# A change to a kernel

A Trainium2 kernel in raw Bass. Each change is traced through the code before it is run; then its result is given, and at the end why.

## The inputs

From the reference program:

~~~python
D_MODEL = 1024
BATCH = 1
SEQ = 512
DEPTH = 1
DEC_BATCH = 1
DEC_SEQ = 64
PAST_LEN = 1024
CHUNK = 64
N_META = 16
POOL_W = D_MODEL // 2
POOL_WINDOWS = (2, 4, 8, 16)
N_POOL_GROUPS = len(POOL_WINDOWS)
POOL_GC = POOL_W // N_POOL_GROUPS
POOL_STATE = max(POOL_WINDOWS) - 1
SB_HEADS = 8
SB_HEAD_DIM = 64
ATTN_W = SB_HEADS * SB_HEAD_DIM
QBLOCK = 128
D_FF = 4 * D_MODEL
IN_W = POOL_W + 3 * ATTN_W + 2 * D_MODEL
LN_EPS = 1e-5
ALPHA = (2.0 * DEPTH) ** 0.25
BETA_INIT = (8.0 * DEPTH) ** -0.25
SB_SCALE = SB_HEAD_DIM ** -0.5
kernel_name = "hybrid_pool_stickbreak_streaming_step"
_drawn_inputs = setup_inputs
def setup_inputs(seed: int = 0) -> dict:
    key = jax.random.key(seed)
    ks = jax.random.split(key, 24)
    def nrm(k, shape, scale):
        return jax.random.normal(k, shape, jnp.float32) * scale
    return {
        "x_prompt": nrm(ks[0], (BATCH, SEQ, D_MODEL), 1.0),
        "x_sample": nrm(ks[1], (DEC_BATCH, DEC_SEQ, D_MODEL), 1.0),
        "cache_k": nrm(ks[2], (DEPTH, DEC_BATCH, PAST_LEN, SB_HEADS, SB_HEAD_DIM), 1.0),
        "cache_v": nrm(ks[3], (DEPTH, DEC_BATCH, PAST_LEN, SB_HEADS, SB_HEAD_DIM), 1.0),
        "state_pool": nrm(ks[4], (DEPTH, DEC_BATCH, POOL_STATE, POOL_W), 1.0),
        "meta": nrm(ks[5], (N_META, D_MODEL), 1.0),
        "ln_in_g": 1.0 + nrm(ks[6], (D_MODEL,), 0.05),
        "ln_in_b": nrm(ks[7], (D_MODEL,), 0.02),
        "w_in": nrm(ks[8], (DEPTH, D_MODEL, IN_W), D_MODEL ** -0.5),
        "b_in": nrm(ks[9], (DEPTH, IN_W), 0.02),
        "w_pool_grp": nrm(ks[10], (DEPTH, N_POOL_GROUPS, POOL_GC, POOL_GC), POOL_GC ** -0.5),
        "pool_scale": 1.0 + nrm(ks[11], (DEPTH, POOL_W), 0.1),
        "w_br_pool": nrm(ks[12], (DEPTH, POOL_W, D_MODEL), POOL_W ** -0.5 * BETA_INIT),
        "w_br_attn": nrm(ks[13], (DEPTH, ATTN_W, D_MODEL), ATTN_W ** -0.5 * BETA_INIT),
        "w_out": nrm(ks[14], (DEPTH, D_MODEL, D_MODEL), D_MODEL ** -0.5 * BETA_INIT),
        "b_out": nrm(ks[15], (DEPTH, D_MODEL), 0.02),
        "ln1_g": 1.0 + nrm(ks[16], (DEPTH, D_MODEL), 0.05),
        "ln1_b": nrm(ks[17], (DEPTH, D_MODEL), 0.02),
        "w_mlp1": nrm(ks[18], (DEPTH, D_MODEL, D_FF), D_MODEL ** -0.5 * BETA_INIT),
        "b_mlp1": nrm(ks[19], (DEPTH, D_FF), 0.02),
        "w_mlp2": nrm(ks[20], (DEPTH, D_FF, D_MODEL), D_FF ** -0.5 * BETA_INIT),
        "b_mlp2": nrm(ks[21], (DEPTH, D_MODEL), 0.02),
        "ln2_g": 1.0 + nrm(ks[22], (DEPTH, D_MODEL), 0.05),
        "ln2_b": nrm(ks[23], (DEPTH, D_MODEL), 0.02),
    }
def setup_inputs(seed=0):
    import zlib
    import numpy as np
    out = dict(_drawn_inputs(seed))
    spreads = {}
    factors = {'cache_k': 8.0,
     'cache_v': 3.957,
     'state_pool': 4.142,
     'ln_in_b': 2.737,
     'pool_scale': 3.919,
     'b_out': 3.435,
     'ln1_b': 2.84,
     'b_mlp1': 6.828,
     'b_mlp2': 3.356,
     'ln2_b': 2.912}
    for name, (base, spread) in spreads.items():
        noise = np.random.default_rng([zlib.crc32(name.encode()), seed]).standard_normal(out[name].shape)
        drawn = base * np.exp(spread * noise) if base else spread * noise
        out[name] = __import__('jax').numpy.asarray(drawn.astype(out[name].dtype))
    for name, factor in factors.items():
        out[name] = (out[name] * factor).astype(out[name].dtype)
    return out
~~~

## The kernel

This version passes the check below. Parts that the changes do not touch are left out, as marked.

~~~python
from contextlib import ExitStack
import concourse.bass as bass
from concourse import mybir
F32 = mybir.dt.float32
F32R = mybir.dt.float32r
BF16 = mybir.dt.bfloat16
ALU = mybir.AluOpType
ACT = mybir.ActivationFunctionType
P = 128
D_MODEL, META, SEQ, DEC, PAST = 1024, 16, 512, 64, 1024
HEADS, HD = 8, 64
ATTN_W, POOL_W, D_FF = HEADS * HD, 512, 4096
POOL_WINDOWS = (2, 4, 8, 16)
STATE = max(POOL_WINDOWS) - 1
T = META + SEQ + DEC
TA = SEQ + DEC
HT, HA = T // 2, TA // 2
KC = D_MODEL // P
# ... lines 19 to 23 left out
BANK = 512
EXP_AND_LN, SIGMOIDS, ROOTS = 6, 2, 3
UNIT = KC * P
U_K, U_Q, U_V, U_U, U_GATE, U_BR, U_OUT = 0, 4, 8, 12, 16, 32, 40
U_MLP1, U_MLP2 = (48, 80), (64, 96)
UNITS = 112
RAW, SPLIT = 4, 2
N_K, N_Q, N_U, N_GATE, N_BR, N_OUT = 0, 4, 8, 12, 28, 36
# ... lines 32 to 34 left out
V_LNIN_G, V_LNIN_B, V_LN1_G, V_LN1_B, V_LN2_G, V_LN2_B = 44, 52, 60, 68, 76, 84
# ... lines 36 to 58 left out
def encoder_step(nc, x, wstream, vecs_d, bv_d, kc_d, vc_d, state_d, wpool_d, y_out, k_out, v_out, s_out):
    with ExitStack() as ctx:
        base = 16512
        def sb(name, shape, dt, at):
            return nc.alloc_sbuf_tensor_at(name, [P] + shape, dt, offset=base + 4 * at)
        def sem(name):
            return ctx.enter_context(nc.semaphore(name))
        raw = sb("raw", [RAW, UNIT], F32, 0)
        whi = sb("whi", [SPLIT, UNIT], F32R, 4096)
        wlo = sb("wlo", [SPLIT, UNIT], F32R, 6144)
# ... lines 69 to 71 left out
        tri = sb("tri", [P], F32, 18176)
        neg1 = sb("neg1", [P], F32, 18304)
        tri_r = sb("tri_r", [P], F32R, 18432)
        neg1_r = sb("neg1_r", [P], F32R, 18560)
# ... lines 76 to 83 left out
        A0 = 19744
# ... lines 85 to 99 left out
        inv_d = sb("inv_d", [P], F32, A0 + 32832)
# ... lines 101 to 115 left out
        vecs_in, bv_in, wpool_in = sem("vecs_in"), sem("bv_in"), sem("wpool_in")
        kc_in, vc_in, state_in = sem("kc_in"), sem("vc_in"), sem("state_in")
        x_in = [[sem(f"x_in{h}_{k}") for k in range(KC // 2)] for h in range(2)]
        unit_in = [sem(f"unit_in{s}") for s in range(RAW)]
        hi_split, lo_split = sem("hi_split"), sem("lo_split")
        half_done, unit_done = sem("half_done"), sem("unit_done")
        bank_free = [sem("bank_free0"), sem("bank_free1")]
        made, consts = sem("made"), sem("consts")
        q_zero, bq8_done = sem("q_zero"), sem("bq8_done")
        v_ready, k_stored, v_stored, s_stored, y_stored = (
            sem("v_ready"), sem("k_stored"), sem("v_stored"), sem("s_stored"), sem("y_stored"))
        qk_done, abs_done, expn_done, ln_done, sp_done = (
            sem("qk_done"), sem("abs_done"), sem("expn_done"), sem("ln_done"), sem("sp_done"))
        sphi_done, splo_done, later_done, tri_done, w_done, pv_done = (
            sem("sphi_done"), sem("splo_done"), sem("later_done"), sem("tri_done"), sem("w_done"), sem("pv_done"))
        attn_hi_done, attn_lo_done = sem("attn_hi_done"), sem("attn_lo_done")
        win_done, ust_done, pooled = sem("win_done"), sem("ust_done"), sem("pooled")
        pool_mm, pool_scaled, pool_hi_done, pool_lo_done = (
# ... lines 134 to 151 stand in the diff
                if name != "ln_in":
                    names += ["res", "d", "sq", "sum", "sumsq"]
                if name != "ln2":
                    names += ["lo"]
# ... lines 156 to 162 stand in the diff
            def cols(self, h):
                return slice(h * self.hw, (h + 1) * self.hw)
            def shift_bank(self, h):
                return z[:, 2, 0:self.hw] if h == 0 else small[:, 0:self.hw]
            def mean_bank(self, h):
# ... lines 168 to 176 stand in the diff
        def v_bank(t):
            return xo[:, t, :] if t < 2 else lin[:, t - 2, :] if t < 4 else small[:, :]
        @block.sync
        def _(sp):
            def load_unit(q4, j, first=False):
                if not first:
                    sp.wait_ge(lo_split, (q4 - 1) * RAW + j + 1)
                sp.dma_start(raw[:, j, :], wstream[q4 * RAW + j]).then_inc(unit_in[j], 16)
            for h in range(2):
                for k in range(KC // 2):
                    c = ln_in.cols(h)
                    sp.dma_start(ln_in.r[:, 2 * k:2 * k + 2, c], x[:, 2 * k:2 * k + 2, c]).then_inc(x_in[h][k], 16)
# ... lines 189 to 210 left out
        def _(pe):
# ... lines 212 to 218 left out
            def linear(q4, j, n, hi, lo, col, hw, chunk0=0, chunk_ready=None, part=(True, True)):
# ... lines 220 to 228 left out
                if chunk_ready is None:
# ... lines 230 to 235 left out
                    last.then_inc(unit_done, 1)
                else:
# ... lines 238 to 245 left out
                    last.then_inc(unit_done, 1)
            def linear_pair(u, n, hi, lo, col, hw, chunk_ready=None, between=None):
                def mm(e, h, k):
                    c = slice(col + h * hw, col + (h + 1) * hw)
                    return product(lin[:, e, 0:hw], u + e, k, hi[:, k, c], lo[:, k, c], k == 0, k == KC - 1)
                for h in range(2):
# ... lines 252 to 258 stand in the diff
                                split_ready((u + e) // 4, (u + e) % 4)
                            if n + h:
                                pe.wait_ge(bank_free[e], n + h)
                        if chunk_ready is not None and e == 0:
                            chunk_ready(k, h)
                        last = mm(e, h, k)
                        if k == KC - 1:
                            last.then_inc(unit_done if h else half_done, 1)
                            if h and e == 0 and between is not None:
                                between()
            def norm_shift(ln, h):
                pe.matmul(ln.shift_bank(h), inv_d[:, :], ln.r[:, 0, ln.cols(h)], start=True, stop=True)\
                    .then_inc(ln.s["shift_mm"], 1)
            def norm_sums(ln, h, k0=None):
                c = ln.cols(h)
                if ln.direct:
                    pe.wait_ge(ln.s["sum"], ln.direct - 1)
                    pe.matmul(ln.mean_bank(h), inv_d[:, :], ln.sum[:, 0, c], start=True, stop=False)
                    pe.wait_ge(ln.s["sumsq"], ln.direct - 1)
                    pe.matmul(ln.sq_bank(h), inv_d[:, :], ln.sumsq[:, 0, c], start=True, stop=False)
                for i, k in enumerate(range(ln.direct, KC)):
                    pe.wait_ge(ln.half_d[h], i + 1)
                    pe.matmul(ln.mean_bank(h), inv_d[:, :], ln.r[:, k, c], start=(k == 0), stop=(k == KC - 1))
                    pe.wait_ge(*ln.count("half_sq", h, i + 1))
# ... lines 283 to 294 stand in the diff
                linear(0, m, N_K + m, h_hi, h_lo, 0, HT)
            for m in range(4):
                linear(1, m, N_Q + m, h_hi, h_lo, META, HA)
            def values():
                for j in range(4):
# ... lines 300 to 310 left out
                    last.then_inc(unit_done, 1)
            def linear_half(u, h):
                if u < U_GATE:
                    n, col, hw = N_U + u - U_U, 0, HT
                else:
                    n, col, hw = N_GATE + u - U_GATE, META, HA
# ... lines 317 to 359 left out
            def subtract(dst, stationary, src, n):
# ... lines 361 to 515 left out
        def _(act):
            def apart():
                act.wait_ge(consts, 1)
            def split(q4, j):
                act.wait_ge(unit_in[j], 16 * (q4 + 1))
                if not (isinstance(q4, int) and 4 * q4 + j < SPLIT):
                    act.wait_ge(unit_done, 4 * q4 + j - 1)
                nc.scalar.activation(whi[:, j % SPLIT, :], raw[:, j, :], ACT.Copy).then_inc(hi_split, 1)
            def split_next(q4, j):
                split(q4 + (j + 1) // 4, (j + 1) % 4)
# ... lines 526 to 528 left out
            def square_chunk(ln, k, par):
# ... lines 530 to 532 left out
                elif k >= 2:
                    act.wait_ge(ln.s["sumsq"], max(k - 2, 1))
                nc.scalar.activation(ln.sq[:, par, :], ln.r[:, bass.ds(k, 1), :], ACT.Square)\
                    .then_inc(ln.s["sq"], 1)
# ... lines 537 to 550 stand in the diff
                    .then_inc(ln.s["mean"], 1)
            def root(ln, h):
                act.wait_ge(*ln.count("var", h, 2))
                nc.scalar.activation(ln.rstd[:, 0, ln.cols(h)], ln.var[:, 0, ln.cols(h)], ACT.Sqrt)\
                    .then_inc(ln.s["std"], 1)
            def norm_hi(ln, k, h):
                act.wait_ge(*ln.count("scaled", h, k + 1))
                c = ln.cols(h)
                out = ln.r[:, k, c] if ln is ln2 else h_hi[:, k, ln.col + c.start:ln.col + c.stop]
                nc.scalar.activation(out, ln.r[:, k, c], ACT.Identity, bias=vec(ln.b + k))\
                    .then_inc(ln.s["hi"], 1)
            act.dma_start(vecs[:, :], vecs_d).then_inc(vecs_in, 16)
            act.dma_start(wpool[:, :, :], wpool_d).then_inc(wpool_in, 16)
# ... lines 564 to 574 stand in the diff
                norm_hi(ln_in, k, 0)
                if k == 3:
# ... lines 577 to 585 stand in the diff
            for k in range(KC):
                norm_hi(ln_in, k, 1)
                if k == 1:
                    act.wait_ge(half_done, N_K + 1)
                    key_out(0, slice(0, HT), 0)
# ... lines 591 to 599 stand in the diff
                    split_next(0, m)
                act.wait_ge(half_done, N_K + m + 1)
                key_out(m, slice(0, HT), 0)
            act.wait_ge(bq8_done, 1)
            act.wait_ge(q_zero, 1)
            for m in range(4):
                split_next(1, m)
                act.wait_ge(half_done, N_Q + m + 1)
                for e in range(2):
                    rows = slice(64 * e, 64 * e + 64)
# ... lines 610 to 615 stand in the diff
                n = (ZS if i < 3 else ZP) // 2
                pieces = [slice(c * n, (c + 1) * n) for c in range(2)]
                for c in range(2):
                    nc.scalar.activation(sa[:, pieces[c]], zf[:, pieces[c]], ACT.Abs).then_inc(abs_done, 1)
                for c in range(2):
                    act.wait_ge(abs_done, 2 * i + c + 1)
                    nc.scalar.activation(sa[:, pieces[c]], sa[:, pieces[c]], ACT.Exp, scale=-1.0)\
# ... lines 623 to 704 left out
            def out_half(m, h, bank):
                nc.scalar.activation(ln1.r[:, m, ln1.cols(h)], lin[:, bank, 0:HA], ACT.Identity,
                                     bias=vec(V_BOUT + m)).then_inc(bank_free[bank], 1)
            for m in range(6):
                split_next(U_OUT // 4 + m // 4, m % 4)
                act.wait_ge(half_done, N_OUT + m + 1)
# ... lines 711 to 719 stand in the diff
            square_half(ln1, 6, 0)
            square_half(ln1, 7, 0)
            act.wait_ge(unit_done, U_OUT + 7)
            out_half(6, 1, 0)
            mean_out(ln1, 0)
            root(ln1, 0)
            split(U_MLP1[0] // 4, 0)
            act.wait_ge(unit_done, U_OUT + 8)
# ... lines 728 to 739 left out
            def hidden_pair():
                for h in range(2):
                    for e in range(2):
                        if h:
                            act.wait_ge(f_lo_done, e + 1)
                            act.wait_ge(unit_done, U_MLP1[0] + e + 1)
# ... lines 746 to 754 left out
            def hidden(s, it):
# ... lines 756 to 758 left out
                first = isinstance(it, int)
# ... lines 760 to 776 left out
            for s in range(2):
# ... lines 778 to 781 left out
                if s == 0:
                    with act.Fori(0, 4) as it:
                        for j in range(4):
                            m = 2 * it + j // 2
                            split_next(U_MLP2[0] // 4 + it, j)
                            if j % 2:
# ... lines 788 to 791 left out
                                act.wait_ge(unit_done, U_MLP2[0] + 4 * it + j + 1)
# ... lines 793 to 795 left out
                else:
# ... lines 797 to 799 left out
                    split_next(U_MLP2[1] // 4, 3)
                    square_chunk(ln2, 0, 0)
                    with act.Fori(1, 3) as it:
                        for j in range(4):
                            split_next(U_MLP2[1] // 4 + it, j)
                            if j % 2 == 0:
                                square_chunk(ln2, 2 * it - 1 + j // 2, (1 + j // 2) % 2)
                    for j in range(3):
# ... lines 808 to 819 stand in the diff
            stt = nc.vector.scalar_tensor_tensor
            def split(q4, j):
                dve.wait_ge(hi_split, 4 * q4 + j + 1)
                tt(wlo[:, j % SPLIT, :], raw[:, j, :], whi[:, j % SPLIT, :].bitcast(F32), ALU.subtract)\
                    .then_inc(lo_split, 1)
            def split_next(q4, j):
                split(q4 + (j + 1) // 4, (j + 1) % 4)
            def norm_shift(ln, h):
                dve.wait_ge(ln.s["shift_mm"], h + 1)
                nc.vector.tensor_scalar(ln.shift[:, 0, ln.cols(h)], ln.shift_bank(h), D_MODEL / P, None,
                                        ALU.mult).then_inc(ln.s["shift"], 1)
# ... lines 831 to 833 left out
            def shifted_half(ln, k, h):
                c = ln.cols(h)
                tt(ln.r[:, k, c], ln.r[:, k, c], ln.shift[:, 0, c], ALU.subtract).then_inc(ln.half_d[h], 1)
            def variance(ln, h):
                c = ln.cols(h)
                dve.wait_ge(*ln.count("msq", h, 1))
                nc.vector.scalar_tensor_tensor(out=ln.var[:, 0, c], in0=ln.sq_bank(h), scalar=LN_EPS,
                                               in1=ln.var[:, 0, c], op0=ALU.add, op1=ALU.subtract)\
                    .then_inc(ln.s["var"], 1)
                dve.wait_ge(*ln.count("var", h, 1))
                nc.vector.tensor_scalar(ln.var[:, 0, c], ln.var[:, 0, c], LN_EPS, None, ALU.max)\
                    .then_inc(ln.s["var"], 1)
            def centre(ln, h):
                c = ln.cols(h)
                if ln.by_dve[h]:
                    dve.wait_ge(*ln.count("mean", h, 1))
                for k in range(ln.by_dve[h]):
                    tt(ln.r[:, k, c], ln.r[:, k, c], ln.mean[:, 0, c], ALU.subtract)\
                        .then_inc(ln.s["centred_v"], 1)
            def inverse(ln, h):
                c = ln.cols(h)
                dve.wait_ge(*ln.count("std", h, 1))
                nc.vector.reciprocal(ln.rstd[:, 0, c], ln.rstd[:, 0, c]).then_inc(ln.s["rstd"], 1)
                dve.wait_ge(*ln.count("rstd", h, 1))
            def norm_scale(ln, k, h):
                c, n = ln.cols(h), ln.by_dve[h]
                if k < n:
                    dve.wait_ge(*ln.count("centred_v", h, k + 1))
                else:
                    dve.wait_ge(*ln.count("centred_g", h, k - n + 1))
                stt(out=ln.r[:, k, c], in0=ln.r[:, k, c], scalar=vec(ln.g + k), in1=ln.rstd[:, 0, c],
                    op0=ALU.mult, op1=ALU.mult).then_inc(ln.s["scaled"], 1)
            def norm_lo(ln, k, h):
                c = ln.cols(h)
                cc = slice(ln.col + c.start, ln.col + c.stop)
# ... lines 869 to 908 stand in the diff
                    op.then_inc(freed, 1)
            split(0, 2)
            dve.wait_ge(unit_done, U_K + 2)
            add_bias(k_t[:, 1, HT:T], lin[:, 1, 0:HT], V_BIN + C_K + 1, bank_free[1])
            split(0, 3)
            for m in range(2, 4):
                if m == 3:
                    split_next(0, m)
                dve.wait_ge(unit_done, U_K + m + 1)
                add_bias(k_t[:, m, HT:T], lin[:, 1, 0:HT], V_BIN + C_K + m, bank_free[1])
            dve.wait_ge(q_zero, 1)
            for m in range(4):
                split_next(1, m)
                dve.wait_ge(unit_done, U_Q + m + 1)
# ... lines 923 to 928 left out
            def softplus(i):
                n = (ZS if i < 3 else ZP) // 2
                for c in range(2):
                    cols = slice(c * n, (c + 1) * n)
                    dve.wait_ge(ln_done, 2 * i + c + 1)
                    nc.vector.scalar_tensor_tensor(out=sa[:, cols], in0=zf[:, cols], scalar=0.0, in1=sa[:, cols],
                                                   op0=ALU.max, op1=ALU.add).then_inc(sp_done, 1)
            def add_later(i):
# ... lines 937 to 939 left out
                terms = [sa[:, pos * BANK:(pos + 1) * BANK] for pos in range(3)]
# ... lines 941 to 1026 left out
            for m in range(8):
                if m:
                    split_next(U_BR // 4 + m // 4, m % 4)
                for h in range(2):
                    cols = slice(h * HA, (h + 1) * HA)
                    dve.wait_ge(half_done, N_BR + m + 1) if h == 0 else dve.wait_ge(unit_done, U_BR + m + 1)
                    dve.wait_ge(sig_done, 2 * m + 2)
                    tt(br_a[:, h, :], lin[:, h, 0:HA], gates[:, 0, m, cols], ALU.mult)
                    tt(br_b[:, h, :], xo[:, h, 0:HA], gates[:, 1, m, cols], ALU.mult).then_inc(bank_free[h], 1)
                    dve.wait_ge(bank_free[h], N_BR + m + 1)
                    tt(br_a[:, h, :], br_a[:, h, :], br_b[:, h, :], ALU.add).then_inc(br_summed, 1)
# ... lines 1038 to 1043 left out
            def add_residual(m, cols, i):
                for part, done in ((h_hi, hi_added), (h_lo, ln1.s["res"])):
                    c = slice(META + cols.start, META + cols.stop)
                    stt(out=ln1.r[:, m, cols], in0=part[:, m, c].bitcast(F32), scalar=ALPHA,
                        in1=ln1.r[:, m, cols], op0=ALU.mult, op1=ALU.add).then_inc(done, 1)
                    dve.wait_ge(done, i + 1)
            for m in range(6):
# ... lines 1051 to 1056 stand in the diff
                    norm_shift(ln1, 1)
# ... lines 1058 to 1064 stand in the diff
                shifted_half(ln1, m, h)
# ... lines 1066 to 1076 stand in the diff
                        i = 2 * h + e
                        dve.wait_ge(bank_free[e], N_MLP1[0] + h + 1)
                        tt(relu_sq[:, e, :], relu_t[:, e, :], relu_t[:, e, :], ALU.mult).then_inc(f_sq_done, 1)
                        dve.wait_ge(f_sq_done, i + 1)
                        dve.wait_ge(f_hi_done, i + 1)
                        tt(f_lo[:, e, h * HA:(h + 1) * HA], relu_sq[:, e, :],
                           f_hi[:, e, h * HA:(h + 1) * HA].bitcast(F32), ALU.subtract).then_inc(f_lo_done, 1)
                        if h and e == 0:
                            split(U_MLP1[0] // 4, 2)
            def hidden(s, it):
                first = isinstance(it, int)
                if first:
                    hidden_pair()
                for j in range(2 if first else 0, 4):
                    c = 4 * it + j
                    split_next(U_MLP1[s] // 4 + it, j)
                    for h in range(2):
                        dve.wait_ge(bank_free[h], N_MLP1[s] + c + 1)
                        tt(relu_sq[:, h, :], relu_t[:, h, :], relu_t[:, h, :], ALU.mult).then_inc(f_sq_done, 1)
# ... lines 1096 to 1098 left out
                        tt(f_lo[:, bass.ds(c, 1), cols], relu_sq[:, h:h + 1, :],
                           f_hi[:, bass.ds(c, 1), cols].bitcast(F32), ALU.subtract).then_inc(f_lo_done, 1)
            for s in range(2):
# ... lines 1102 to 1120 left out
                else:
                    dve.wait_ge(ln2_added, 2 * KC)
                    U4 = U_MLP2[1] // 4
                    def add_half(it, m, h):
                        if h == 0:
                            dve.wait_ge(half_done, N_MLP2[1] + m + 1)
                        else:
                            dve.wait_ge(unit_done, U_MLP2[1] + 2 * m + 2)
                        cols = slice(h * HA, (h + 1) * HA)
                        tt(ln2.r[:, bass.ds(m, 1), cols], lin[:, h:h + 1, 0:HA], ln2.r[:, bass.ds(m, 1), cols],
                           ALU.add).then_inc(bank_free[h], 1)
                    def shift_last(m):
                        dve.wait_ge(bank_free[1], N_MLP2[1] + m)
                        shifted(ln2, m - 1)
                    split_next(U4, 0)
                    split_next(U4, 1)
                    add_half(0, 0, 0)
                    add_half(0, 0, 1)
# ... lines 1139 to 1151 stand in the diff
                            split_next(U4 + it, 2 * e)
                            shift_last(m)
                            split_next(U4 + it, 2 * e + 1)
                            add_half(it, m, 0)
                            add_half(it, m, 1)
                    split_next(U4 + 3, 0)
                    shift_last(6)
                    split_next(U4 + 3, 1)
                    add_half(3, 6, 0)
                    add_half(3, 6, 1)
                    split_next(U4 + 3, 2)
                    shift_last(7)
                    def last_half(h=1):
                        add_half(3, 7, h)
# ... lines 1166 to 1182 stand in the diff
                nc.gpsimd.tensor_tensor(ln_in.r[:, k, c], ln_in.r[:, k, c], ln_in.shift[:, 0, c], ALU.subtract)\
                    .then_inc(ln_in.half_d[1], 1)
            centre(ln_in, 0)
            centre(ln_in, 1)
            nc.gpsimd.memset(tri[:, :], -1.0).then_inc(made, 1)
            nc.gpsimd.memset(neg1[:, :], -1.0).then_inc(made, 1)
            nc.gpsimd.memset(ident[:, :], 0.0).then_inc(made, 1)
            pool.wait_ge(made, 4)
            nc.gpsimd.affine_select(out=tri[:, :], in_=tri[:, :], compare_op=ALU.is_ge, fill=0.0, base=0,
                                    pattern=[[-1, P]], channel_multiplier=1).then_inc(made, 1)
            nc.gpsimd.affine_select(out=ident[:, :], in_=ident[:, :], compare_op=ALU.not_equal, fill=1.0, base=0,
                                    pattern=[[-1, P]], channel_multiplier=1).then_inc(made, 1)
# ... lines 1195 to 1198 left out
            nc.gpsimd.affine_select(out=mask_diag[:, :], in_=mask_diag[:, :], compare_op=ALU.is_ge, fill=NEG,
                                    base=-1, pattern=[[1, P]], channel_multiplier=-1).then_inc(made, 1)
# ... lines 1201 to 1207 left out
            nc.gpsimd.affine_select(out=mask_tail[:, :], in_=mask_tail[:, :], compare_op=ALU.is_ge, fill=NEG,
                                    base=lead - 1, pattern=[[1, META]], channel_multiplier=-1).then_inc(made, 1)
# ... lines 1210 to 1227 left out
            for g, w in enumerate(POOL_WINDOWS):
                src, reach = u_t[:, g, :], 1
                while reach < w:
                    dst = win[:, (reach.bit_length() - 1) % 2, 0:UT]
                    nc.gpsimd.tensor_tensor(dst[:, 2 * reach - 1:UT], src[:, 2 * reach - 1:UT],
                                            src[:, reach - 1:UT - reach], ALU.add).then_inc(win_done, 1)
# ... lines 1234 to 1250 left out
            def add_chunk(ln, k, par):
                pool.wait_ge(ln.s["d"], k + 1)
                first = isinstance(k, int) and k == 1
                if not first:
                    pool.wait_ge(ln.s["sum"], k - 1)
                nc.gpsimd.tensor_tensor(ln.sum[:, 0:1, :], ln.r[:, 0:1, :] if first else ln.sum[:, 0:1, :],
                                        ln.r[:, bass.ds(k, 1), :], ALU.add).then_inc(ln.s["sum"], 1)
                pool.wait_ge(ln.s["sq"], k + 1)
                if not first:
# ... lines 1260 to 1270 stand in the diff
    from concourse.bass_utils import run_bass_kernel_spmd as run
    def units(w):
        n = w.shape[1] // P
# ... lines 1274 to 1284 left out
    cols = [a["b_in"][0], a["pool_scale"][0], a["b_out"][0], a["ln_in_g"], a["ln_in_b"], a["ln1_g"][0],
            a["ln1_b"][0], a["ln2_g"][0], a["ln2_b"][0], a["b_mlp1"][0], a["b_mlp2"][0]]
# ... lines 1287 to 1309 left out
~~~

## The check

Each version is built for the chip and then run in the instruction-level simulator with its race detector on. The run must end, and the outputs must be finite and agree with the reference within bounds. A version can fail by a data race, a semaphore race, a deadlock, NaN or inf, wrong values, a read of memory that it has not written, or a refusal by the build. The simulator fills memory that was never written with NaN and refuses most reads of bytes that still belong to an earlier tile.

## Change 1, to the kernel above

~~~diff
--- before.py
+++ after.py
@@ -134,18 +134,20 @@
             sem("pool_mm"), sem("pool_scaled"), sem("pool_hi_done"), sem("pool_lo_done"))
         sig_done, br_gated, br_summed, mix_hi_done, mix_lo_done = (
             sem("sig_done"), sem("br_gated"), sem("br_summed"), sem("mix_hi_done"), sem("mix_lo_done"))
+        shift1_done = sem("shift1_done")
         hi_added = sem("hi_added")
+        pair_added, pair_sq_added = sem("pair_added"), sem("pair_sq_added")
         b1_loaded, ln2_added = sem("b1_loaded"), sem("ln2_added")
         relu_done, f_hi_done, f_sq_done, f_lo_done = (
             sem("relu_done"), sem("f_hi_done"), sem("f_sq_done"), sem("f_lo_done"))
         class Norm:
-            def __init__(self, name, width, r_at, tmp_at, g, b, col, direct, by_dve):
+            def __init__(self, name, width, r_at, tmp_at, g, b, col, direct, by_dve, sq_slots=2):
                 self.w, self.hw, self.g, self.b, self.col = width, width // 2, g, b, col
                 self.direct, self.by_dve = direct, by_dve
                 self.r = sb(name + "_r", [KC, width], F32, A0 + r_at)
                 t = [sb(f"{name}_{s}", [n, width], F32, A0 + tmp_at + o * width)
                      for s, n, o in (("shift", 1, 0), ("sum", 1, 1), ("sumsq", 1, 2), ("mean", 1, 3),
-                                     ("var", 1, 4), ("rstd", 1, 5), ("sq", 2, 6))]
+                                     ("var", 1, 4), ("rstd", 1, 5), ("sq", sq_slots, 6))]
                 self.shift, self.sum, self.sumsq, self.mean, self.var, self.rstd, self.sq = t
                 names = ["shift_mm", "shift", "half_sq", "terms", "msq", "mean", "var", "std", "rstd", "centred_v",
                          "centred_g", "scaled", "hi"]
@@ -156,7 +158,8 @@
                 self.s = {s: sem(f"{name}_{s}") for s in names}
                 self.half_d = [sem(f"{name}_half_d{h}") for h in range(2)]
                 last = KC - direct
-                self.per = {"half_sq": last, "terms": last, "msq": 1, "mean": 1, "var": 2, "std": 1, "rstd": 1,
+                self.terms = last if direct else KC // 2
+                self.per = {"half_sq": last, "terms": self.terms, "msq": 1, "mean": 1, "var": 2, "std": 1, "rstd": 1,
                             "scaled": KC, "hi": KC, "lo": KC, "centred_v": by_dve[0], "centred_g": KC - by_dve[0]}
             def count(self, name, h, n):
                 return self.s[name], h * self.per[name] + n
@@ -168,9 +171,10 @@
                 return z[:, h, 0:self.hw]
             def sq_bank(self, h):
                 return xo[:, h, 0:self.hw]
-        ln_in = Norm("ln_in", T, 18752, 23488, V_LNIN_G, V_LNIN_B, 0, 0, (3, 0))
-        ln1 = Norm("ln1", TA, 0, 4608, V_LN1_G, V_LN1_B, META, 6, (3, 0))
-        ln2 = Norm("ln2", TA, 0, 23040, V_LN2_G, V_LN2_B, META, 7, (3, 3))
+        ln_in = Norm("ln_in", T, 18752, 23488, V_LNIN_G, V_LNIN_B, 0, 0, (3, 0), 4)
+        pair_sum = sb("pair_sum", [KC // 2, T], F32, A0 + 23488 + 10 * T)
+        ln1 = Norm("ln1", TA, 0, 4608, V_LN1_G, V_LN1_B, META, 6, (0, 0))
+        ln2 = Norm("ln2", TA, 0, 23040, V_LN2_G, V_LN2_B, META, 7, (2, 2))
         block = ctx.enter_context(nc.Block())
         def vec(col):
             return vecs[:, bass.ds(col, 1)]
@@ -252,7 +256,10 @@
                     if chunk_ready is None:
                         steps = [(e, k) for e in range(2) for k in range(KC)]
                     else:
-                        steps = [(e, k) for k in range(KC) for e in range(2)]
+                        steps = [(0, 0), (0, 1), (0, 2)]
+                        for k in range(3, KC):
+                            steps += [(0, k), (1, k - 3)]
+                        steps += [(1, k) for k in range(KC - 3, KC)]
                     for e, k in steps:
                         if k == 0:
                             if h == 0:
@@ -283,12 +290,20 @@
                     pe.matmul(ln.sq_bank(h), inv_d[:, :], ln.sq[:, k % 2, c], start=(k == 0), stop=(k == KC - 1))\
                         .then_inc(ln.s["terms"], 1)
             pe.wait_ge(made, 1)
+            def pair_sums(h):
+                c = ln_in.cols(h)
+                for p in range(KC // 2):
+                    start, stop = p == 0, p == KC // 2 - 1
+                    pe.wait_ge(pair_added, h * (KC // 2) + p + 1)
+                    pe.matmul(ln_in.mean_bank(h), inv_d[:, :], pair_sum[:, p, c], start=start, stop=stop)
+                    pe.wait_ge(pair_sq_added, h * (KC // 2) + p + 1)
+                    pe.matmul(ln_in.sq_bank(h), inv_d[:, :], ln_in.sq[:, 2 * (p % 2), c], start=start, stop=stop)\
+                        .then_inc(ln_in.s["terms"], 1)
             for h in range(2):
                 pe.wait_ge(x_in[h][0], 16)
                 norm_shift(ln_in, h)
-                if h:
-                    norm_sums(ln_in, 0)
-            norm_sums(ln_in, 1)
+            pair_sums(0)
+            pair_sums(1)
             linear_pair(U_K, N_K, h_hi, h_lo, 0, HT,
                         chunk_ready=lambda k, h: pe.wait_ge(*ln_in.count("lo", h, k + 1)))
             for m in range(2, 4):
@@ -537,14 +552,17 @@
             def square_half(ln, k, h):
                 i = k - ln.direct
                 act.wait_ge(ln.half_d[h], i + 1)
-                if i >= 2:
-                    act.wait_ge(*ln.count("terms", h, i - 1))
-                elif ln.direct:
+                slot = k % 2
+                if ln is ln_in:
+                    slot = k % 4
+                    if k >= 4:
+                        act.wait_ge(*ln.count("terms", h, k // 2 - 1))
+                else:
                     act.wait_ge(ln.s["sumsq"], ln.direct - 1)
-                nc.scalar.activation(ln.sq[:, k % 2, ln.cols(h)], ln.r[:, k, ln.cols(h)], ACT.Square)\
+                nc.scalar.activation(ln.sq[:, slot, ln.cols(h)], ln.r[:, k, ln.cols(h)], ACT.Square)\
                     .then_inc(ln.s["half_sq"], 1)
             def mean_out(ln, h):
-                act.wait_ge(*ln.count("terms", h, KC - ln.direct))
+                act.wait_ge(*ln.count("terms", h, ln.terms))
                 nc.scalar.activation(ln.var[:, 0, ln.cols(h)], ln.mean_bank(h), ACT.Square)\
                     .then_inc(ln.s["msq"], 1)
                 nc.scalar.activation(ln.mean[:, 0, ln.cols(h)], ln.mean_bank(h), ACT.Copy)\
@@ -564,11 +582,17 @@
             use_tables(ROOTS)
             for k in range(KC):
                 square_half(ln_in, k, 0)
+                if k == 3:
+                    act.wait_ge(ln_in.s["shift_mm"], 2)
+                    nc.scalar.activation(ln_in.shift[:, 0, ln_in.cols(1)], ln_in.shift_bank(1), ACT.Copy,
+                                         scale=D_MODEL / P).then_inc(shift1_done, 1)
             mean_out(ln_in, 0)
             root(ln_in, 0)
-            for k in range(KC):
+            for k in range(4):
                 square_half(ln_in, k, 1)
             split(0, 0)
+            for k in range(4, KC):
+                square_half(ln_in, k, 1)
             split(0, 1)
             act.wait_ge(vecs_in, 16)
             for k in range(KC):
@@ -577,9 +601,6 @@
                     mean_out(ln_in, 1)
                 if k == 5:
                     root(ln_in, 1)
-            act.wait_ge(made, 5)
-            nc.scalar.activation(tri_r[:, :], tri[:, :], ACT.Copy)
-            nc.scalar.activation(neg1_r[:, :], neg1[:, :], ACT.Copy).then_inc(consts, 1)
             def key_out(m, c, bank):
                 nc.scalar.activation(k_t[:, m, c], lin[:, bank, 0:HT], ACT.Identity,
                                      bias=vec(V_BIN + C_K + m)).then_inc(bank_free[bank], 1)
@@ -591,9 +612,8 @@
                 if k == 2:
                     act.wait_ge(half_done, N_K + 2)
                     key_out(1, slice(0, HT), 1)
-            act.wait_ge(unit_done, U_K + 1)
+            split(0, 2)
             key_out(0, slice(HT, T), 0)
-            split(0, 2)
             split(0, 3)
             for m in range(2, 4):
                 if m == 3:
@@ -610,6 +630,9 @@
                     last = nc.scalar.activation(q_t[rows, 2 * m + e, 0:HA], lin[rows, 0, 0:HA], ACT.Identity,
                                                 bias=bq8[rows, m:m + 1], scale=SB_SCALE)
                 last.then_inc(bank_free[0], 1)
+            act.wait_ge(made, 5)
+            nc.scalar.activation(tri_r[:, :], tri[:, :], ACT.Copy)
+            nc.scalar.activation(neg1_r[:, :], neg1[:, :], ACT.Copy).then_inc(consts, 1)
             use_tables(EXP_AND_LN)
             def softplus_tail(i):
                 act.wait_ge(qk_done, i + 1)
@@ -711,9 +734,10 @@
                 out_half(m, 0, 0)
                 act.wait_ge(unit_done, U_OUT + m + 1)
                 out_half(m, 1, 1)
+                if m == 5:
+                    split(U_OUT // 4 + 1, 3)
                 for k in SHIFT_AFTER[m]:
                     square_chunk(ln1, k, k % 2)
-            split(U_OUT // 4 + 1, 3)
             for e in range(2):
                 act.wait_ge(half_done, N_OUT + 6 + e + 1)
                 out_half(6 + e, 0, e)
@@ -808,12 +832,17 @@
                         split_next(U_MLP2[1] // 4 + 3, j)
                         if j % 2 == 0:
                             square_chunk(ln2, 5 + j // 2, (1 + j // 2) % 2)
-            for h in range(2):
-                square_half(ln2, 7, h)
-                mean_out(ln2, h)
-                root(ln2, h)
-                for k in range(KC):
-                    norm_hi(ln2, k, h)
+            square_half(ln2, 7, 0)
+            mean_out(ln2, 0)
+            root(ln2, 0)
+            square_half(ln2, 7, 1)
+            for k in range(KC):
+                norm_hi(ln2, k, 0)
+                if k == 3:
+                    mean_out(ln2, 1)
+            root(ln2, 1)
+            for k in range(KC):
+                norm_hi(ln2, k, 1)
         @block.vector
         def _(dve):
             tt = nc.vector.tensor_tensor
@@ -869,40 +898,60 @@
                 dve.wait_ge(*ln.count("hi", h, k + 1))
                 stt(out=h_lo[:, k, cc], in0=ln.r[:, k, c], scalar=vec(ln.b + k), in1=h_hi[:, k, cc].bitcast(F32),
                     op0=ALU.add, op1=ALU.subtract).then_inc(ln.s["lo"], 1)
-            def normalise(ln, first_work):
-                variance(ln, 0)
-                centre(ln, 0)
-                first_work()
-                inverse(ln, 0)
-                for h in range(2):
-                    for k in range(KC):
-                        norm_scale(ln, k, h)
-                        if ln is not ln2 and k:
-                            norm_lo(ln, k - 1, h)
-                        if h == 0 and k == 4 and ln is not ln2:
-                            variance(ln, 1)
-                            centre(ln, 1)
-                    if ln is not ln2:
-                        norm_lo(ln, KC - 1, h)
-                    if h == 0:
-                        if ln is ln2:
-                            last_half()
-                            variance(ln, 1)
-                            centre(ln, 1)
-                        inverse(ln, 1)
+            def scale_half(ln, h, between=None):
+                for k in range(KC):
+                    norm_scale(ln, k, h)
+                    if ln is not ln2 and k:
+                        norm_lo(ln, k - 1, h)
+                    if between is not None:
+                        between(k)
+                if ln is not ln2:
+                    norm_lo(ln, KC - 1, h)
+            def add_pair(p, h):
+                c, n = ln_in.cols(h), h * (KC // 2)
+                dve.wait_ge(ln_in.half_d[h], 2 * p + 2)
+                tt(pair_sum[:, p, c], ln_in.r[:, 2 * p, c], ln_in.r[:, 2 * p + 1, c], ALU.add)\
+                    .then_inc(pair_added, 1)
+            def add_pair_sq(p, h):
+                c, slot = ln_in.cols(h), 2 * (p % 2)
+                dve.wait_ge(*ln_in.count("half_sq", h, 2 * p + 2))
+                tt(ln_in.sq[:, slot, c], ln_in.sq[:, slot, c], ln_in.sq[:, slot + 1, c], ALU.add)\
+                    .then_inc(pair_sq_added, 1)
             norm_shift(ln_in, 0)
             dve.wait_ge(ln_in.s["shift"], 1)
-            for k in range(KC):
-                dve.wait_ge(x_in[0][k // 2], 16)
-                shifted_half(ln_in, k, 0)
-            norm_shift(ln_in, 1)
+            for p in range(KC // 2):
+                dve.wait_ge(x_in[0][p], 16)
+                shifted_half(ln_in, 2 * p, 0)
+                shifted_half(ln_in, 2 * p + 1, 0)
+                if p:
+                    add_pair_sq(p - 1, 0)
+                add_pair(p, 0)
+            add_pair_sq(3, 0)
+            add_pair(0, 1)
+            add_pair_sq(0, 1)
+            variance(ln_in, 0)
+            centre(ln_in, 0)
+            inverse(ln_in, 0)
+            add_pair(1, 1)
+            add_pair_sq(1, 1)
+            split(0, 0)
+            add_pair(2, 1)
+            add_pair_sq(2, 1)
             dve.wait_ge(vecs_in, 16)
+            def between_in(k):
+                if k == 1:
+                    add_pair(3, 1)
+                    add_pair_sq(3, 1)
+                if k == 2:
+                    split(0, 1)
+                if k == 5:
+                    variance(ln_in, 1)
+                if k == 6:
+                    inverse(ln_in, 1)
+            scale_half(ln_in, 0, between_in)
+            scale_half(ln_in, 1)
             nc.vector.tensor_scalar(bq8[:, :], vecs[:, V_BIN + C_Q:V_BIN + C_Q + 4], SB_SCALE, None, ALU.mult)\
                 .then_inc(bq8_done, 1)
-            def first_splits():
-                split(0, 0)
-                split(0, 1)
-            normalise(ln_in, first_splits)
             def add_bias(out, src, col, freed=None):
                 op = nc.vector.tensor_scalar(out, src, vec(col), None, ALU.add)
                 if freed is not None:
@@ -1051,6 +1100,8 @@
                 split_next(U_OUT // 4 + m // 4, m % 4)
                 dve.wait_ge(bank_free[0], N_OUT + m + 1)
                 dve.wait_ge(bank_free[1], N_OUT + m + 1)
+                if m == 5:
+                    split(U_OUT // 4 + 1, 3)
                 add_residual(m, slice(0, TA), m)
                 if m == 2:
                     norm_shift(ln1, 0)
@@ -1058,7 +1109,6 @@
                     dve.wait_ge(ln1.s["shift"], 2)
                 for k in SHIFT_AFTER[m]:
                     shifted(ln1, k)
-            split(U_OUT // 4 + 1, 3)
             def out_half(m, h):
                 dve.wait_ge(bank_free[m - 6], N_OUT + 6 + h + 1)
                 add_residual(m, ln1.cols(h), 6 + 2 * h + m - 6)
@@ -1066,11 +1116,16 @@
             out_half(6, 0)
             out_half(7, 0)
             out_half(6, 1)
-            def last_out():
-                split(U_MLP1[0] // 4, 0)
-                out_half(7, 1)
-                split(U_MLP1[0] // 4, 1)
-            normalise(ln1, last_out)
+            variance(ln1, 0)
+            inverse(ln1, 0)
+            out_half(7, 1)
+            def between_1(k):
+                if k == 5:
+                    variance(ln1, 1)
+                if k == 6:
+                    inverse(ln1, 1)
+            scale_half(ln1, 0, between_1)
+            scale_half(ln1, 1)
             def hidden_pair():
                 for h in range(2):
                     for e in range(2):
@@ -1139,13 +1194,13 @@
                     dve.wait_ge(bank_free[1], N_MLP2[1] + 1)
                     nc.vector.tensor_copy(ln2.var[:, 0, 0:1], ln2.r[:, 0, TA - 1:TA]).then_inc(ln2.s["res"], 1)
                     split_next(U4, 2)
+                    split_next(U4, 3)
+                    add_half(0, 1, 0)
+                    add_half(0, 1, 1)
                     norm_shift(ln2, 0)
                     norm_shift(ln2, 1)
                     dve.wait_ge(ln2.s["shift"], 2)
-                    split_next(U4, 3)
                     shifted(ln2, 0)
-                    add_half(0, 1, 0)
-                    add_half(0, 1, 1)
                     with dve.Fori(1, 3) as it:
                         for e in range(2):
                             m = 2 * it + e
@@ -1166,17 +1221,25 @@
                         dve.wait_ge(bank_free[h], N_MLP2[1] + 8)
                         shifted_half(ln2, 7, h)
                     last_half(0)
-            normalise(ln2, lambda: None)
+                    variance(ln2, 0)
+                    centre(ln2, 0)
+                    inverse(ln2, 0)
+                    last_half()
+                    scale_half(ln2, 0)
+                    variance(ln2, 1)
+                    centre(ln2, 1)
+                    inverse(ln2, 1)
+                    scale_half(ln2, 1)
         @block.gpsimd
         def _(pool):
             nc.gpsimd.memset(inv_d[:, :], 1.0 / D_MODEL).then_inc(made, 1)
-            def centre(ln, h):
+            def centre(ln, h, first=0, stop=KC):
                 pool.wait_ge(*ln.count("mean", h, 1))
                 c = ln.cols(h)
-                for k in range(ln.by_dve[h], KC):
+                for k in range(max(first, ln.by_dve[h]), stop):
                     nc.gpsimd.tensor_tensor(ln.r[:, k, c], ln.r[:, k, c], ln.mean[:, 0, c], ALU.subtract)\
                         .then_inc(ln.s["centred_g"], 1)
-            pool.wait_ge(ln_in.s["shift"], 2)
+            pool.wait_ge(shift1_done, 1)
             for k in range(KC):
                 pool.wait_ge(x_in[1][k // 2], 16)
                 c = ln_in.cols(1)
@@ -1260,11 +1323,21 @@
                     pool.wait_ge(ln.s["sumsq"], k - 1)
                 nc.gpsimd.tensor_tensor(ln.sumsq[:, 0, :], ln.sq[:, 0, :] if first else ln.sumsq[:, 0, :],
                                         ln.sq[:, par, :], ALU.add).then_inc(ln.s["sumsq"], 1)
-            for ln in (ln1, ln2):
-                for k in range(1, ln.direct):
-                    add_chunk(ln, k, k % 2)
-                centre(ln, 0)
-                centre(ln, 1)
+            def first_lo(j):
+                pool.wait_ge(hi_split, U_MLP1[0] + j + 1)
+                nc.gpsimd.tensor_tensor(wlo[:, j % SPLIT, :], raw[:, j, :], whi[:, j % SPLIT, :].bitcast(F32),
+                                        ALU.subtract).then_inc(lo_split, 1)
+            for k in range(1, ln1.direct):
+                add_chunk(ln1, k, k % 2)
+            centre(ln1, 0, 0, 3)
+            first_lo(0)
+            centre(ln1, 0, 3)
+            first_lo(1)
+            centre(ln1, 1)
+            for k in range(1, ln2.direct):
+                add_chunk(ln2, k, k % 2)
+            centre(ln2, 0)
+            centre(ln2, 1)
 def kernel(**inputs):
     import numpy as np
     import concourse.bacc as bacc
~~~

### Trace

1. Hunks in order.
 - New semaphores `shift1_done`, `pair_added`, `pair_sq_added`. `Norm` gains `sq_slots` and `self.terms`.
 - `ln_in.sq` has 4 slots; new buffer `pair_sum` [4, T]. `by_dve` becomes (0,0) for ln1 and (2,2) for ln2.
 - `linear_pair` order skews e=1 by three chunks.
 - PE: `pair_sums` replaces `norm_sums` for ln_in (banks z[h], xo[h]).
 - ACT: `square_half` slots, shift copy for half 1, reordered squares and splits; consts copies move after Q; the unit-0 wait moves into `split(0, 2)`; `split(U_OUT // 4 + 1, 3)` moves into m == 5; ln2 tail reordered.
 - DVE: `normalise` is replaced by `scale_half` with callbacks; pair adds; bq8 later; ln1 and ln2 sequences reordered.
 - Pool: `centre` takes a range, waits on `shift1_done`, and `first_lo` writes wlo for units 48 and 49.

2. Space. `ln_in.sq` ends at 23488 + 10*592 = 29408 words past A0, and `pair_sum` ends at 31776, below `inv_d` at 32832. `inv_d` ends at 16512 + 4*(19744+32832+128) = 227328 bytes, under 229376. Does another buffer live in words 28224 to 31776 during the first norm? The other A0 layouts and early cache loads are left out, so this cannot be closed or faulted from the print.

3. ln_in half 0. DVE at p shifts chunks 2p and 2p+1, runs `add_pair_sq(p - 1, 0)`, then `add_pair(p, 0)` waiting `half_d` at 2p+2. Is slot reuse ordered? ACT k=4 writes slot 0 after terms 1; k=5 writes slot 1 after 5//2-1 = 1; k=6 and 7 wait 2. Terms 1 means PE has read slot 0, and PE waited `pair_sq_added` 1, so DVE has read slots 0 and 1. At p=3, `add_pair_sq(2, 0)` needs half_sq 6, which needs only terms 1. `add_pair_sq(3, 0)` needs 8, whose squares need terms 2, available from p=1. No cycle. `mean_out` waits 4, the last terms.

4. Half 1 shift. ACT at k == 3 waits shift_mm 2. PE issues both `norm_shift` matmuls before `pair_sums(0)`, so PE is not waiting on ACT there. ACT copies `small` with scale 8 and increments `shift1_done`; Pool then writes r and `half_d[1]`. ScalarE may read PSUM, and the Trainium skill's activation page says copy is in every table set, so ROOTS suffices. The DVE increment of `shift` stays at 1 and the printed Pool wait for 2 is gone.

5. Half 1 sums against the splits. ACT squares 0 to 3, `split(0, 0)`, squares 4 to 7, `split(0, 1)`. Count for k=4 is terms 4+1 = 5. DVE issues `add_pair(0, 1)` and `add_pair_sq(0, 1)` (half_sq 10) before `variance(ln_in, 0)`, so it arrives. k=6 waits 6; DVE's `add_pair_sq(1, 1)` needs half_sq 12, already made. DVE's `split(0, 0)` waits hi_split 1, before k=4 on ACT. `add_pair_sq(2, 1)` needs 14, squares 4 and 5 only. At scale k=1 DVE needs 16, and ACT squares 6 and 7 need terms 6 only. At k=2 `split(0, 1)` finds hi_split 2. All pass.

6. Callbacks inside scaling. At k=5 DVE waits msq of half 1; ACT makes it after `norm_hi(3, 0)`, needing scaled 4, already issued. At k=6 `inverse` waits std; ACT's root is at its k=5, needing scaled 6, and var 4, made at DVE k=5. Passes.

7. Centring writes. Does Pool overwrite r while DVE's pair add still reads it? Pool waits mean, which follows terms 4 (or 8), and PE waited `pair_added` for every pair. ACT made its squares earlier. Chunks 0 to 2 of half 0 are DVE's, counted by `centred_v`; half 1 counts 5+n on `centred_g`. Ordered.

8. `linear_pair`. Steps give (0,0)..(0,3),(1,0),(0,4),(1,1) up to (0,7),(1,4), then (1,5)..(1,7): each pair once and in k order. `chunk_ready` runs for e=0 only, and chunk k precedes (1,k). With U_K, h=1, bank 0 waits `bank_free[0]` 1 from ACT at its k == 1. ACT needs scaled 10 and half_done 1, and of the lo values the latter needs only those of half 0. DVE's `norm_lo(0, 1)` waits hi 9, issued before ACT reaches that wait. No cycle.

9. `split(0, 2)` waits unit_done 4*0+2-1 = 1, exactly the removed `U_K + 1`. The following `key_out(0, slice(HT, T), 0)` is therefore still after unit 0's last matmul.

10. Consts move. `apart()` on ACT waits consts 1; is it called before the new position? Splits, norm_hi, key_out and the Q loop between the two positions contain no call. PE's waits in the left-out lines precede tri_r uses in attention; none is printed earlier. `made` 5 still guards the reads. bq8 now follows both scalings, still before ACT's `bq8_done` wait can be needed by DVE.

11. Unit 47 earlier. ACT `split(11, 3)` waits unit_done 46, already met by m=5's wait. DVE waits hi_split 48 after both bank_free waits of m=5; ACT issues it right after those evacuations, before its chunk squares. No cycle.

12. `first_lo`. Two engines now increment `lo_split`. Can 49 come before DVE's 48? Pool has first waited ln1's mean, which follows terms, then `half_d[0]` from DVE instructions after that split; the VectorE queue is strict FIFO, as the Trainium skill says on its PSUM page. Can DVE's 51 beat Pool's 50? DVE waits hi_split 51, ACT waits unit_done 49, and unit 48's last half follows PE's use of unit 49 in half 0, which needed lo_split 50. Ordered. The wlo slots are free since ACT waited unit_done 47 and 48. Operands are SBUF only, legal for GpSimd.

13. ln1. With by_dve 0, `centred_g` per half is 8, and Pool does 3, then 5, then 8. Pool's `first_lo(0)` needs ACT `split(12, 0)`, after `root(ln1, 0)`, which needs DVE variance, as before the change ahead of `out_half(7, 1)`. `between_1` at k=6 needs ACT's `root(ln1, 1)` no later than norm_hi(6). That line is among 728 to 739, left out; the printed ln_in loop has it at k=5, but ln1's place is unproved. The second split of unit 49 is left out too.

14. ln2. DVE's `split_next(U4, 3)` is unit 100, needing unit_done 99; `add_half(0, 1, 1)` needs unit_done 100, whose lo 100 is already made. ACT's `square_chunk(ln2, 0, 0)` comes after that split and blocks nothing DVE needs first. The tail: `last_half()` precedes `scale_half`, so ACT's `square_half(ln2, 7, 1)` before the norm_hi loop can finish. `mean_out` at k=3 precedes DVE's variance; root after the loop precedes DVE's `inverse`. centred counts are 2 and 6 per half. Passes.

15. Weighing. No printed line yields a fault. The riskiest new access is Pool's wlo write, closed by ACT's unit_done wait before hi_split. What remains open is the left-out layout beneath `pair_sum` and the left-out place of ln1's second root; either could produce a race or a deadlock. The forecast is a pass.

Verdict before the run: it passes the check (chance of passing: 78 in 100).

### Result

The version deadlocked.

~~~text
DeadlockException: Deadlock detected!
simulate(): machine quiescent with 58 timeline(s) still parked — deadlock:
  core 0 I-136: parked on SemWait { wait: SyncWait { sync_type: semaphore, id: 119, ant_name: Some("lo_split"), wait_mode: sem_ge_imm, wait_value: Some(1), wait_reg: None }, receive_overhead_ns: 0 }
  core 0 I-257: parked on SemWait { wait: SyncWait { sync_type: semaphore, id: 161, ant_name: Some("pair_sq_added"), wait_mode: sem_ge_imm, wait_value: Some(5), wait_reg: None }, receive_overhead_ns: 29 }
  core 0 I-4883: parked on SemWait { wait: SyncWait { sync_type: semaphore, id: 174, ant_name: Some("ln_in_var"), wait_mode: sem_ge_imm, wait_value: Some(2), wait_reg: None }, receive_overhead_ns: 8 }
[cut]
~~~

## Trying a fix

The printed part of the message, which is cut, shows three of 58 parked timelines. The wait for `ln_in_var` at 2 is ACT's `root(ln_in, 0)`; `pair_sq_added` at 5 is PE's `pair_sums(1)` at p = 0; `lo_split` at 1 matches SP's `load_unit(1, 0)`. DVE runs `add_pair_sq(0, 1)` before `variance(ln_in, 0)`. That add waits for `half_sq` 8 + 2 = 10, but ACT makes half 1's squares only after `root(ln_in, 0)`, which needs both increments of that variance. ACT and DVE therefore wait on each other, and PE and SP starve behind them. Step 5 checked that the squares serve the add, but not what precedes the squares. The change's DVE order set this off. A repair must issue the variance first; moving the one pair add past it keeps ACT's order.

~~~diff
--- before.py
+++ after.py
@@ -929,6 +929,6 @@
             add_pair_sq(3, 0)
             add_pair(0, 1)
+            variance(ln_in, 0)
             add_pair_sq(0, 1)
-            variance(ln_in, 0)
             centre(ln_in, 0)
             inverse(ln_in, 0)
~~~

The variance needs only `msq` 1, which follows half 0's four pair sums, so ACT's root completes and squares 0 and 1 bring `half_sq` to 10. The add then gives `pair_sq_added` 5, and ACT's k = 4 can pass at `terms` 5. No count, slot or buffer changes. In ln1 and ln2 the printed variance already precedes what ACT makes after its root. The left-out memory layout under `pair_sum` and the place of ln1's second root remain risks. Chance of passing: 85 in 100.

The patched version passed the check.

The run confirms the cure: the patched version passed, though it was not run on a chip. The try's "A repair must issue the variance first" is false: if ACT made squares 0 and 1 of half 1 before `root(ln_in, 0)`, that would also break the cycle (not run). One pair add loses its place ahead of the variance, and now stands before `centre(ln_in, 0)`.

## Why change 1 failed

An engine that works in order must not wait for a count whose increments another engine issues behind a wait for the first engine's own later work. The rule comes from the code's waits and from the Trainium skill's PSUM page, which states that the ScalarE and VectorE queues are strict FIFO. Before the change, half 1's squares fed PE only, and DVE reached the variance of half 0 with no wait for them. A chip would hang as well (not run).

The trace in hindsight. Step 5 went wrong. It says "DVE issues `add_pair(0, 1)` and `add_pair_sq(0, 1)` (half_sq 10) before `variance(ln_in, 0)`, so it arrives." It listed ACT's work as starting at squares 0 to 3 and dropped the two context lines in front, `mean_out(ln_in, 0)` and `root(ln_in, 0)`. The line `act.wait_ge(*ln.count("var", h, 2))` in `root`, set against the order that the step itself quoted, shows the fault, and all of these lines are printed.

The counts in that step (5, 6, 10, 12, 14) are right; its "All pass" is not. Step 15's "No printed line yields a fault" falls with it. Its open doubts, the bytes under `pair_sum` and the place of ln1's second root, are not what the message reports, and the patched version passed with both unchanged. Step 6 checked `root` for half 1 only; no step asked what `root(ln_in, 0)` waits for.

To carry over. When a wait is placed ahead of other work on one in-order engine, list everything the other engine issues before the awaited increment, waits included, and check whether any of it needs, directly or through a third engine, the work that now stands behind the wait.
